# A change to a kernel

A Trainium2 kernel in raw Bass. Each change is traced through the code before it is run; then its result is given, and at the end why.

## The inputs

From the reference program:

~~~python
D_MODEL = 1024
BATCH = 1
SEQ = 256
DEPTH = 2
GRID_W = 64
CTX_LEN = 256
EPS = 1e-6
ROPE_THETA = 10000.0
Q_BLOCK = 128
D_MIX = D_MODEL
DA_HEADS = 4
DA_QK = 32
DA_V = 2 * DA_QK
DA_WIDTH = DA_HEADS * DA_V
DA_IN = 2 * DA_HEADS * 2 * DA_QK + DA_HEADS * DA_V
SSD_HEADS = 8
SSD_P = 64
SSD_INNER = SSD_HEADS * SSD_P
SSD_GROUPS = 2
SSD_STATE = 64
SSD_CONV = 3
SSD_CHUNK = 128
SSD_CONV_DIM = SSD_INNER + 2 * SSD_GROUPS * SSD_STATE
SSD_IN = SSD_INNER + SSD_CONV_DIM + 2 * SSD_HEADS
MLA_HEADS = 4
MLA_Q_RANK = 256
MLA_KV_RANK = 128
MLA_NOPE = 64
MLA_ROPE = 32
MLA_V = 64
MLA_WIDTH = MLA_HEADS * MLA_V
MLA_IN = MLA_Q_RANK + MLA_KV_RANK + MLA_ROPE
MLA_SCALE = (MLA_NOPE + MLA_ROPE) ** -0.5
IN_WIDTH = DA_IN + SSD_IN + MLA_IN
N_EXPERTS = 16
N_GROUPS = 4
TOP_K = 2
D_EXPERT = 512
kernel_name = 'hybrid_dit_diffattn_ssd_mla_moe'
~~~

The reference program's inputs, by name, type and shape:

~~~text
x: float32 [1, 256, 1024]
c: float32 [1, 1024]
ctx: float32 [1, 256, 1024]
c_ctx: float32 [1024]
norm_mix_g: float32 [2, 1024]
norm_ffn_g: float32 [2, 1024]
w_mod: float32 [2, 1024, 6144]
b_mod: float32 [2, 6144]
w_in: float32 [2, 1024, 2480]
w_out: float32 [2, 1024, 1024]
da_lambda: float32 [2, 4, 32]
da_subln_g: float32 [2, 64]
ssd_conv_w: float32 [2, 3, 768]
ssd_conv_b: float32 [2, 768]
ssd_dt_bias: float32 [2, 2, 8]
ssd_a_log: float32 [2, 2, 8]
ssd_d: float32 [2, 8]
ssd_norm_g: float32 [2, 512]
mla_q_norm_g: float32 [2, 256]
mla_kv_norm_g: float32 [2, 128]
mla_w_uq: float32 [2, 256, 384]
mla_w_ukv: float32 [2, 128, 512]
router_w: float32 [1024, 16]
router_bias: float32 [16]
exp_w_gate: float32 [2, 16, 1024, 512]
exp_w_up: float32 [2, 16, 1024, 512]
exp_w_down: float32 [2, 16, 512, 1024]
final_norm_g: float32 [1024]
~~~

## The kernel

This version passes the check below. Parts that the changes do not touch are left out, as marked.

~~~python
import math
from contextlib import ExitStack
import numpy as np
import concourse.bass as bass
from concourse import mybir
ALU = mybir.AluOpType
ACT = mybir.ActivationFunctionType
F32 = mybir.dt.float32
I32 = mybir.dt.int32
AX = mybir.AxisListType
P = 128
DM = 1024
KT = DM // P
NCTX, NLAT = 256, 256
T = NCTX + NLAT
TT = T // P
# ... lines 17 to 26 left out
NE, NG, DE = 16, 4, 512
# ... lines 28 to 35 left out
RING = 4
# ... lines 37 to 102 left out
def hybrid_dit_kernel(nc, consts, x, c, ctx, c_ctx, norm_mix_g, norm_ffn_g, w_mod, b_mod, w_in, w_out, da_lambda,
# ... lines 104 to 106 left out
    with ExitStack() as stack:
# ... lines 108 to 110 left out
        def S(name, layer=None):
            key = name if layer is None else f"{name}_{layer}"
            if key not in sems:
                sems[key] = stack.enter_context(nc.semaphore(key))
            return sems[key]
        FIRST_T = [0, 2]
# ... lines 117 to 121 left out
        h = sb("h", P, KT, T)
        u = sb("u", P, KT, T)
# ... lines 124 to 126 left out
        cond = sb("cond", P, KT, 32)
        modrow = sb("modrow", P, 512)
        mod = sb("mod", P, DEPTH, 48, 2)
        gain = sb("gain", P, DEPTH, 2, KT, 2)
        wuq = sb("wuq", P, 2, DA_H * HD)
        wukv = sb("wukv", P, 512)
        rw = sb("rw", P, KT, NE)
        rstd = sb("rstd", P, T)
        small = sb("small", P, 64)
# ... lines 136 to 164 left out
        y_acc = take(512)
# ... lines 166 to 192 left out
        squares = take(KT * T, 0).rearrange("p (k t) -> p k t", t=T)
        u_rows = [nc.dram_tensor(f"u_rows{l}", (T - P * FIRST_T[l], DM), F32, kind="Internal").ap() for l in range(DEPTH)]
        y_rows = [nc.dram_tensor(f"y_rows{l}", (2 * T, DM), F32, kind="Internal").ap() for l in range(DEPTH)]
        ps = stack.enter_context(nc.psum_tensor("ps", [P, 8, 512], F32))
# ... lines 197 to 204 left out
        after = [("in", 1, n, 0) for n in ("x", "bcv", "dtm", "qk", "z")] + [("out", 1, n, 0) for n in range(2)]
        second = len(chunks) + NE * PER_EXPERT
        moe_base.append(second + len(after))
        ring_at = {k: i for i, k in enumerate(chunks)}
        ring_at.update({k: second + i for i, k in enumerate(after)})
# ... lines 210 to 217 left out
        def squares_of(name):
            return squares if name.endswith("ffn") else u
        NORMS = ["0mix", "0ffn", "1mix", "1ffn", "final"]
        eights = {n: 8 * i for i, n in enumerate(NORMS)}
        ready_base = dict(zip(NORMS, (0, 16, 32, 48, 56)))
        units0 = len(attention_units(0))
        def ut_count(layer, t, half):
            return 2 * (TT * layer + t - FIRST_T[layer]) + half
        entry = {}
        released = {}
        filled, evacuated = S("bank_filled"), S("bank_evacuated")
# ... lines 229 to 249 left out
        def _(pe):
# ... lines 251 to 254 left out
            def open_bank(name):
                i = len(entry)
                entry[name] = i
                if i >= 2:
                    pe.wait_ge(evacuated, i - 1)
                return ps[:, i % 2, :]
            def close_bank(last):
                last.then_inc(filled, 1)
            def read_back(name):
                pe.wait_ge(evacuated, entry[name] + 1)
            def tr(dst, src):
                n = src.shape[0]
                return nc.tensor.transpose(dst, src, ident[0:n, 0:n])
            def modulation(part):
# ... lines 269 to 271 left out
                if kk == 4:
                    pe.wait_ge(S("modrow_ready"), group + 1)
                    for s in range(4):
                        last = tr(bank[:, P * s:P * s + P], modrow[:, P * s:P * s + P])
# ... lines 276 to 293 left out
            def mean_square(name, ready, src, n, c0):
                bank = open_bank(name)
                for k in range(n):
                    pe.wait_ge(ready[0], ready[1] + k + 1)
                    last = nc.tensor.matmul(bank[:, 0:T - c0], ones_mean[:, :], src[:, k, c0:T], start=(k == 0),
                                            stop=(k == n - 1))
                close_bank(last)
            def norm_mean(name, c0):
                pe.wait_ge(S("squares_summed"), NORMS.index(name) + 1)
                bank = open_bank(f"ms{name}")
                close_bank(nc.tensor.matmul(bank[:, 0:T - c0], ones_mean[:, :], rstd[:, c0:T], start=True, stop=True))
            def feature_major(name, w, n, c0, ready=None, width=P, row=0):
                bank = open_bank(name)
                for k in range(KT):
                    if ready is not None:
                        pe.wait_ge(S("u_ready"), ready + 2 * (k + 1))
                    last = nc.tensor.matmul(bank[row:row + width, 0:T - c0], w[:, k, n:n + width], u[:, k, c0:T],
                                            start=(k == 0), stop=(k == KT - 1))
                close_bank(last)
            def token_major(name, w, n, width, tiles):
                bank = open_bank(name)
                for i, t in enumerate(tiles):
                    for k in range(KT):
                        last = nc.tensor.matmul(bank[:, i * width:(i + 1) * width], u[:, k, P * t:P * t + P],
                                                w[:, k, n:n + width], start=(k == 0), stop=(k == KT - 1))
                close_bank(last)
            def in_chunk(l, n):
                width = 432 if n == "dtm" else 512
                w = wait_chunk(("in", l, n, 0))
                return w[:, 0:KT * width].rearrange("p (k n) -> p k n", n=width)
            def free_chunk(key, name):
                released[ring_at[key]] = (filled, entry[name] + 1)
            def project(l):
                first = FIRST_T[l]
                w = in_chunk(l, "x")
                for m in range(4):
                    feature_major(f"xbc{l}{m}", w, P * m, 0, ready_base[f"{l}mix"] if m == 0 else None)
# ... lines 331 to 351 left out
            def latents_mean(l):
                c0 = P * FIRST_T[l]
                mean_square(f"cqms{l}", (S("latent_sq"), 3 * l), latent_sq, 2, c0)
                mean_square(f"ckvms{l}", (S("latent_sq"), 3 * l + 2), latent_sq[:, 2:3, :], 1, 0)
            def latents_up(l):
                c0 = P * FIRST_T[l]
                pe.wait_ge(S("wu_landed"), 32 * (l + 1))
                pe.wait_ge(S("latent_normed"), 3 * l + 3)
                for hh in range(DA_H):
                    bank = open_bank(f"qm{l}{hh}")
                    for m in range(2):
                        last = nc.tensor.matmul(bank[0:HD, 0:T - c0], wuq[:, m, HD * hh:HD * hh + HD],
                                                latent[:, m, c0:T], start=(m == 0), stop=(m == 1))
                    close_bank(last)
                for hh in range(DA_H):
                    bank = open_bank(f"km{l}{hh}")
                    close_bank(nc.tensor.matmul(bank[0:NOPE, :], wukv[:, P * hh:P * hh + NOPE], latent[:, 2, :],
                                                start=True, stop=True))
                wv = wukv[:, :].rearrange("p (h n) -> p h n", n=P)[:, :, NOPE:P]
                for i in range(2):
                    bank = open_bank(f"vm{l}{i}")
# ... lines 373 to 377 left out
                    close_bank(last)
            def rotate(l):
                for m in range(4):
                    if m == 2 and l == 0:
                        project_z(l, TT - 1)
                    read_back(f"qk{l}{m}")
                    bank = open_bank(f"qkrot{l}{m}")
                    close_bank(nc.tensor.matmul(bank[:, 0:NLAT], cst[:, C_ROT:C_ROT + P], qk[:, m, NCTX:T],
                                                start=True, stop=True))
                for hh in range(DA_H):
                    read_back(f"qm{l}{hh}")
                    bank = open_bank(f"qmrot{l}{hh}")
                    close_bank(nc.tensor.matmul(bank[0:HD, 0:NLAT], cst[0:HD, C_MROT:C_MROT + HD],
                                                qm[0:HD, hh, NCTX:T], start=True, stop=True))
                read_back(f"kr{l}")
                bank = open_bank(f"krrot{l}")
                close_bank(nc.tensor.matmul(bank[NOPE:HD, 0:NLAT],
                                            cst[NOPE:HD, C_ROT + NOPE:C_ROT + HD], km[NOPE:HD, 0, NCTX:T],
                                            start=True, stop=True))
            def scan_start(l):
                pe.wait_ge(S("xbc_ready"), 6 * l + 6)
                for t in range(TT):
                    bank = open_bank(f"xs{l}{t}")
                    for m in range(4):
                        last = tr(bank[:, P * m:P * m + P], xbc[:, m, P * t:P * t + P])
                    close_bank(last)
                bank = open_bank(f"btok{l}")
                for t in range(TT):
                    last = tr(bank[:, P * t:P * t + P], xbc[:, 4, P * t:P * t + P])
                close_bank(last)
                pe.wait_ge(S("da_ready"), l + 1)
                bank = open_bank(f"cum{l}")
# ... lines 410 to 412 left out
                close_bank(nc.tensor.matmul(bank[:, 64:128], ones[:, :], sc[:, 2, :], start=True, stop=True))
            def scan_states(l):
                read_back(f"btok{l}")
                for n, (d, t, _) in enumerate(state_steps(l)):
                    pe.wait_ge(S("xde_ready", l), n + 1)
                    bank = open_bank(f"state{l}{n}")
# ... lines 419 to 421 left out
                    close_bank(last)
                    if z_after(l, n) is not None:
                        project_z(l, z_after(l, n))
            def scan_tiles(l):
                first = FIRST_T[l]
                for i, t in enumerate(range(first, TT)):
                    for g in range(2):
                        bank = open_bank(f"cb{l}{t}{g}")
# ... lines 430 to 432 left out
                        close_bank(last)
# ... lines 434 to 438 left out
                        for b in range(2):
                            last = nc.tensor.matmul(ps[:, 2 + b, :], ones[:, :],
                                                    ew[:, d, 4 * b:4 * b + 4, :].rearrange("p h i -> p (h i)"),
                                                    start=True, stop=True)
                        last.then_inc(S("rows_cast", l), 1)
                        spare(3 - d)
                    if i == 0:
                        pe.wait_ge(S("states_done"), l + 1)
                    else:
                        pe.wait_ge(S("y_banks_read", l), i)
                    for d in range(2):
                        pe.wait_ge(S("w_ready", l), 2 * i + d + 1)
                        for hh in range(SSD_H):
                            last = nc.tensor.matmul(ps[:, 4, 64 * hh:64 * hh + 64], ew[:, d, hh, :],
                                                    xdt[:, d, 64 * hh:64 * hh + 64], start=(d == 0 and hh == 0),
                                                    stop=(d == 1 and hh == 7), skip_group_check=True)
                        for g in range(2):
                            r = slice(64 * g, 64 * g + 64)
                            last = nc.tensor.matmul(ps[:, 5 + g, 256 * d:256 * d + 256], xbc[r, 5, P * t:P * t + P],
                                                    state[r, d, t, :], start=True, stop=True)
                    last.then_inc(S("y_summed", l), 1)
                    if i > 0:
# ... lines 461 to 467 stand in the diff
                for m in range(4):
                    last = tr(bank[:, P * m:P * m + P], y_acc[:, P * m:P * m + P])
                close_bank(last)
            def attention(l):
# ... lines 472 to 479 stand in the diff
                            pe.wait_ge(S("exp_done"), before + s - 1)
                        pair = 2 + 2 * (s % 2)
                        if kind == "da":
                            r0 = 64 * (hh % 2)
                            for m in range(2):
                                r = slice(r0 + 32 * m, r0 + 32 * m + 32)
                                last = nc.tensor.matmul(ps[:, pair + m, 0:nk], qk[r, hh // 2, P * t:P * t + P],
                                                        qk[r, 2 + hh // 2, 0:nk], start=True, stop=True)
                        else:
                            last = nc.tensor.matmul(ps[:, pair, 0:nk], qm[0:HD, hh, P * t:P * t + P],
                                                    km[0:HD, hh, 0:nk], start=True, stop=True)
                        last.then_inc(S("scores_done"), 1)
                    n = s - 2
                    if 0 <= n < len(units):
                        kind, t, hh, nk = units[n]
                        if kind == "da":
                            pe.wait_ge(S("mixed"), before // 2 + sum(1 for x in units[:n + 1] if x[0] == "da"))
                        else:
                            pe.wait_ge(S("exp_done"), before + n + 1)
                        if n >= 2:
                            pe.wait_ge(S("probs_t_ready"), before + n - 1)
                        for k in range(nk // P):
                            last = tr(ps[:, 6 + n % 2, P * k:P * k + P], probs[:, n % 3, 0, P * k:P * k + P])
# ... lines 503 to 512 left out
                            last = nc.tensor.matmul(ps[:, g % 2, 64 * hh:64 * hh + 64], probs_t[:, n % 2, k, :],
                                                    v[:, k, 64 * hh:64 * hh + 64], start=(k == 0),
                                                    stop=(k == nk // P - 1))
                        last.then_inc(S("heads_done"), 1)
                    g = head_part(s, LAG_TURN)
                    if g is not None:
                        pe.wait_ge(S("o_ready"), groups_before + g + 1)
                        for m in range(2):
                            last = tr(ps[:, g % 2, 256 + P * m:256 + P * m + P],
                                      o_sb[:, units[DA_H * g][0] == "ml", P * m:P * m + P])
                        last.then_inc(S("o_turned"), 1)
            def out_projection(l):
                c0 = P * FIRST_T[l]
                pe.wait_ge(S("o_placed"), (units0 * l + len(attention_units(l))) // DA_H)
                for n in range(2):
                    w = wait_chunk(("out", l, n, 0)).rearrange("p (k n) -> p k n", n=512)
                    for m in range(4):
                        name = f"mix{l}{4 * n + m}"
                        bank = open_bank(name)
                        for k in range(KT):
                            last = nc.tensor.matmul(bank[:, 0:T - c0], w[:, k, P * m:P * m + P], u[:, k, c0:T],
                                                    start=(k == 0), stop=(k == KT - 1))
# ... lines 535 to 547 stand in the diff
                    for half in range(2):
                        n = ut_count(l, t, half)
                        if n >= 2:
                            pe.wait_ge(S("ut_taken"), n - 1)
                        for m in range(4):
                            last = tr(ps[:, 2 + half, P * m:P * m + P], u[:, 4 * half + m, P * t:P * t + P])
                        last.then_inc(S("ut_turned"), 1)
            def places(l):
                tiles = range(FIRST_T[l], TT)
                pe.wait_ge(S("chosen_ready"), l + 1)
                bank = open_bank(f"places{l}")
                chosen = rt[:, 11, :, :]
                for t in tiles:
                    for t2 in range(FIRST_T[l], t):
                        nc.tensor.matmul(bank[:, NE * t:NE * t + NE], ones[:, :], chosen[:, t2, :],
                                         start=(t2 == FIRST_T[l]), stop=False)
                    nc.tensor.matmul(bank[:, NE * t:NE * t + NE], tri[0], chosen[:, t, :],
                                     start=(t == FIRST_T[l]), stop=True)
                for t in tiles:
                    last = nc.tensor.matmul(bank[:, NE * TT:NE * TT + NE], ones[:, :], chosen[:, t, :],
                                            start=(t == FIRST_T[l]), stop=(t == TT - 1))
                close_bank(last)
            def experts(l):
                base, tiles = moe_base[l], range(FIRST_T[l], TT)
# ... lines 572 to 574 left out
                with pe.Fori(0, n_more + 1) as p:
                    with pe.Fori(0, NE // GROUP) as q:
                        for j in range(GROUP):
                            for i, t in enumerate(tiles):
# ... lines 579 to 591 left out
                    def turn_x(q, n, half):
# ... lines 593 to 597 left out
                        for m in range(4):
                            k = 4 * half + m
                            last = tr(ps[:, 4, P * m:P * m + P], x_slots[:, n % GATHERS, P * k:P * k + P])
                        last.then_inc(S("x_turned", l), 1)
                    def project_up(q, n, kind):
# ... lines 603 to 605 left out
                        for k in range(KT):
                            last = nc.tensor.matmul(ps[:, 2 * (n % 2) + kind, :], x_t[:, n % 2, k, :], w[:, k, :],
                                                    start=(k == 0), stop=(k == KT - 1))
# ... lines 609 to 618 left out
                    def turn_hidden(q, n):
                        pe.wait_ge(S("hid_ready", l), p * NE + q * GROUP + (n + 1))
                        for f in range(4):
                            last = tr(ps[:, 5, P * f:P * f + P], hid[:, P * f:P * f + P])
# ... lines 623 to 645 left out
            def add_experts(l):
                tiles = range(FIRST_T[l], TT)
                pe.wait_ge(S("y_combined", l), len(tiles))
                for m in range(KT):
                    bank = open_bank(f"y{l}{m}")
                    for t in tiles:
                        last = tr(bank[:, P * t:P * t + P], y_tok[:, t, P * m:P * m + P])
                    close_bank(last)
            pe.wait_ge(S("const_landed"), 16 * (1 + n_vec_dmas))
            pe.wait_ge(S("ones_ready"), 2)
            bank = open_bank("vecs")
            for l in range(DEPTH):
                last = tr(bank[:, P * l:P * l + NVECS[l]], vecrows[0:NVECS[l], l, :])
            close_bank(last)
            for t in range(TT):
                pe.wait_ge(S("tokens_landed", t), 16)
                for half in range(2):
                    bank = open_bank(f"h{t}{half}")
                    for m in range(4):
                        last = tr(bank[:, P * m:P * m + P], tok[:, t, 512 * half + P * m:512 * half + P * m + P])
                    close_bank(last)
            for l in range(DEPTH):
# ... lines 668 to 686 left out
                c0 = P * FIRST_T[l]
                norm_mean(f"{l}ffn", c0)
# ... lines 689 to 694 left out
            for t in (2, 3):
                for half in range(2):
                    bank = open_bank(f"out{t}{half}")
                    for m in range(4):
                        k = 4 * half + m
                        pe.wait_ge(S("u_ready"), ready_base["final"] + k + 1)
                        last = tr(bank[:, P * m:P * m + P], u[:, k, P * t:P * t + P])
                    close_bank(last)
        @block.vector
        def _(dve):
            step = Tally(S("vector_step"))
            read = Tally(evacuated)
            def link(ins):
                dve.wait_ge(step.sem, step.by(ins))
            def claim(name):
                assert read.n == entry[name], (name, read.n, entry[name])
                dve.wait_ge(filled, read.n + 1)
                return ps[:, read.n % 2, :]
            def emptied(ins):
                read.by(ins)
# ... lines 715 to 717 left out
            tt, ts, stt = v.tensor_tensor, v.tensor_scalar, v.scalar_tensor_tensor
            def modulation(part):
# ... lines 720 to 732 left out
                if g != 1:
                    n, at_v = (0, V_GMIX) if g == 0 else (1, V_GFFN)
                    scale = mod[:, l, 8:16, :] if g == 0 else mod[:, l, 32:40, :]
                    stt(gain[:, l, n, :, :], scale, 1.0,
                        vec[:, l, at_v:at_v + KT].unsqueeze(2).to_broadcast([P, KT, 2]), ALU.add,
# ... lines 738 to 743 left out
            def add_square(name, c0, k):
# ... lines 745 to 748 left out
                ins = tt(rstd[:, c0:T], sq[:, 0, c0:T] if k == 1 else rstd[:, c0:T], sq[:, k, c0:T], ALU.add)
                if k < KT - 1:
# ... lines 751 to 753 left out
            def norm(name, c0):
                bank = claim(f"ms{name}")
                emptied(ts(rstd[:, c0:T], bank[:, 0:T - c0], EPS, None, ALU.add))
# ... lines 757 to 759 left out
                for k in range(KT):
                    tt(u[:, k, c0:T], h[:, k, c0:T], rstd[:, c0:T], ALU.mult).then_inc(S("u_scaled"), 1)
            def project(l):
                first = FIRST_T[l]
                for m in range(6):
                    bank = claim(f"xbc{l}{m}").rearrange("p (s t) -> p s t", s=2)
# ... lines 766 to 769 left out
                    emptied(stt(acc[:, :, 0:255], bank[:, :, 1:256], w[:, 2:3], acc[:, :, 0:255], ALU.mult, ALU.add))
                for i in range(2):
                    emptied(v.tensor_copy(v_da[:, 2 * i:2 * i + 2, :],
                                          claim(f"v{l}{i}").rearrange("p (t n) -> p t n", n=256)))
                bank = claim(f"dt{l}")[:, 0:64].rearrange("p (t d h) -> p d t h", t=TT, d=2)
                emptied(tt(sc[:, 0, :].rearrange("p (d t h) -> p d t h", d=2, t=TT), bank,
                           bcast[:, l, B_DTB:B_DTB + 16].rearrange("p (d h) -> p d h", d=2).unsqueeze(2)
                           .to_broadcast([P, 2, TT, SSD_H]), ALU.add))
                for m in range(3):
                    emptied(v.tensor_copy(latent[:, m, :], claim(f"lat{l}{m}")))
                emptied(v.tensor_copy(km[NOPE:HD, 0, :], claim(f"kr{l}")[NOPE:HD, :]))
            def take_qk(l, m):
                c0 = 0 if m >= 2 or l == 0 else NCTX
                emptied(v.tensor_copy(qk[:, m, c0:T], claim(f"qk{l}{m}")[:, 0:T - c0]))
            def take_z(l, t):
                emptied(v.tensor_copy(z[:, t, :], claim(f"z{l}{t}")))
            def latents_mean(l):
                c0 = P * FIRST_T[l]
                bank = claim(f"cqms{l}")
                emptied(ts(r_lat[:, 0, c0:T], bank[:, 0:T - c0], DM / QR, EPS, ALU.mult, ALU.add))
                bank = claim(f"ckvms{l}")
                emptied(ts(r_lat[:, 1, :], bank, DM / KVR, EPS, ALU.mult, ALU.add))
            def latents_norm(l):
                c0 = P * FIRST_T[l]
                dve.wait_ge(S("r_lat_ready"), 2 * l + 2)
                for m in range(3):
                    g = vec[:, l, V_QG + m:V_QG + m + 1]
                    cc = c0 if m < 2 else 0
                    stt(latent[:, m, cc:T], latent[:, m, cc:T], g, r_lat[:, m // 2, cc:T], ALU.mult,
                        ALU.mult).then_inc(S("latent_normed"), 1)
            def latents_up(l):
                c0 = P * FIRST_T[l]
                for hh in range(DA_H):
                    emptied(v.tensor_copy(qm[0:HD, hh, c0:T], claim(f"qm{l}{hh}")[0:HD, 0:T - c0]))
                for hh in range(DA_H):
                    emptied(v.tensor_copy(km[0:NOPE, hh, :], claim(f"km{l}{hh}")[0:NOPE, :]))
                for i in range(2):
                    emptied(v.tensor_copy(v_ml[:, 2 * i:2 * i + 2, :],
                                          claim(f"vm{l}{i}").rearrange("p (t n) -> p t n", n=256)))
            def rope(dst, bank, cos, sin, r):
                emptied(tt(rope_tmp[r, :], bank[r, 0:NLAT], sin[r, :], ALU.mult))
# ... lines 811 to 813 left out
            def rotate(l):
                cos, sin = cst[:, C_COS:C_COS + NLAT], cst[:, C_SIN:C_SIN + NLAT]
                for m in range(4):
                    if m == 2 and l == 0:
                        take_z(l, TT - 1)
                    rope(qk[:, m, NCTX:T], claim(f"qkrot{l}{m}"), cos, sin, slice(0, P))
                for hh in range(DA_H):
                    rope(qm[0:HD, hh, NCTX:T], claim(f"qmrot{l}{hh}"), cst[:, C_MCOS:C_MCOS + NLAT],
                         cst[:, C_MSIN:C_MSIN + NLAT], slice(0, HD))
                rope(km[NOPE:HD, 0, NCTX:T], claim(f"krrot{l}"), cos, sin, slice(NOPE, HD))
# ... lines 824 to 827 left out
            def steps_one(l):
                dve.wait_ge(S("dt_exp"), 2 * l + 1)
                ts(sc[:, 3, :], sc[:, 2, :], 1.0, None, ALU.add).then_inc(S("dt_u"), 1)
            def steps_end(l):
                dve.wait_ge(S("dt_u"), l + 1)
                link(ts(sc[:, 4, :], sc[:, 3, :], 1.0, None, ALU.is_equal))
# ... lines 834 to 847 left out
            def scan_start(l):
                for t in range(TT):
                    emptied(v.tensor_copy(xbc[:, 0:4, P * t:P * t + P],
                                          claim(f"xs{l}{t}").rearrange("p (m n) -> p m n", n=P)))
                emptied(v.tensor_copy(b_tok, claim(f"btok{l}").rearrange("p (t n) -> p t n", n=P)))
                bank = claim(f"cum{l}")
                emptied(v.tensor_copy(sc[:, 8:10, :], bank[:, 0:128].rearrange("p (a n) -> p a n", n=64)))
                own_read()
                tt(sc[:, 10, :], sc[:, 9, :], sc[:, 8, :], ALU.subtract).then_inc(S("cum_ready"), 1)
            def scan_states(l):
# ... lines 858 to 863 left out
                for n, (d, t, nxt) in enumerate(state_steps(l)):
                    bank = claim(f"state{l}{n}")
# ... lines 866 to 870 left out
                                  dec.unsqueeze(2).to_broadcast([64, 4, 64]), ALU.mult)
                    link(last)
                    emptied(tt(state[:, d, nxt, :], state[:, d, nxt, :], bank[:, 0:256], ALU.add))
                    own_read()
                    if z_after(l, n) is not None:
                        take_z(l, z_after(l, n))
                dve.sem_inc(S("states_done"), 1)
            def scan_tiles(l):
                first = FIRST_T[l]
                for i, t in enumerate(range(first, TT)):
                    if i:
                        dve.wait_ge(S("w_ready", l), 2 * i)
                    for g in range(2):
                        bank = claim(f"cb{l}{t}{g}")
                        for d in range(2):
                            last = tt(gm[:, d, g, :], bank[:, 0:P], tri[d], ALU.mult)
                        emptied(last)
                    for d in range(2):
                        n = 2 * i + d
                        dve.wait_ge(S("rows_cast", l), n + 1)
                        for hh in range(SSD_H):
                            last = ts(ew[:, d, hh, :], ps[:, 2 + hh // 4, P * (hh % 4):P * (hh % 4) + P],
# ... lines 893 to 898 stand in the diff
                    spare(1)
                    dve.wait_ge(S("y_summed", l), i + 1)
                    for d, dst in ((1, y_two), (0, y_acc)):
                        last = tt(dst.rearrange("p (g h n) -> p g h n", g=2, h=4),
                                  ps[:, 5:7, 256 * d:256 * d + 256].rearrange("p g (h n) -> p g h n", h=4),
                                  sc[:, 3, 32 * d + 8 * t:32 * d + 8 * t + 8].rearrange("p (g h) -> p g h", g=2)
                                  .unsqueeze(3).to_broadcast([P, 2, 4, SSD_P]), ALU.mult)
                    link(last)
                    link(tt(y_acc, y_acc, y_two, ALU.add))
                    tt(y_acc, y_acc, ps[:, 4, :], ALU.add).then_inc(S("y_banks_read", l), 1)
                    dve.wait_ge(S("y_banks_read", l), i + 1)
                    dve.wait_ge(S("skip_ready", l), i + 1)
# ... lines 911 to 921 stand in the diff
                    last = ts(u[:, 2 + m, P * t:P * t + P], bank[:, P * m:P * m + P],
                              vec[:, l, V_SSDG + m:V_SSDG + m + 1], None, ALU.mult)
                emptied(last)
            def lam(l):
                lv = bcast[:, l, B_LAM:B_LAM + 128].rearrange("p (a b n) -> p a b n", a=2, b=2)
                link(tt(o_sq[:, 0:64].rearrange("p (a n) -> p a n", a=2), lv[:, :, 0, :], lv[:, :, 1, :], ALU.mult))
                v.tensor_reduce(small[:, 4:6], o_sq[:, 0:64].rearrange("p (a n) -> p a n", a=2), AX.X,
                                ALU.add).then_inc(S("lam_sums"), 1)
                dve.wait_ge(S("lam_exp"), l + 1)
                link(tt(small[:, 8:9], small[:, 7:8], small[:, 6:7], ALU.subtract))
                link(ts(small[:, 8:9], small[:, 8:9], lam_init(l), None, ALU.subtract))
            def attention(l):
                units = attention_units(l)
# ... lines 935 to 940 stand in the diff
                        pair = 2 + 2 * (s % 2)
                        dve.wait_ge(S("scores_done"), units0 * l + s + 1)
                        link(v.tensor_reduce(mx[:, s, 0:nm], ps[:, pair:pair + nm, 0:nk], AX.X, ALU.max))
                        ts(nb[:, s, 0:nm], mx[:, s, 0:nm], -(DA_SCALE if kind == "da" else MLA_SCALE), None,
                           ALU.mult).then_inc(S("max_ready"), 1)
                    n = s - 1
                    if 0 <= n < len(units):
                        kind, t, hh, nk = units[n]
                        dve.wait_ge(S("exp_done"), units0 * l + n + 1)
                        if kind == "da":
                            link(v.reciprocal(rr[:, n, :], rs[:, n, :]))
                            link(tt(rr[:, n, 1:2], rr[:, n, 1:2], small[:, 8:9], ALU.mult))
                            link(ts(probs[:, n % 3, 1, 0:nk], probs[:, n % 3, 1, 0:nk], rr[:, n, 1:2], None, ALU.mult))
                            stt(probs[:, n % 3, 0, 0:nk], probs[:, n % 3, 0, 0:nk], rr[:, n, 0:1],
                                probs[:, n % 3, 1, 0:nk], ALU.mult, ALU.add).then_inc(S("mixed"), 1)
                        else:
                            link(v.reciprocal(rr[:, n, 0:1], rs[:, n, 0:1]))
                    for lag, part in ((LAG_OUT, take_out), (LAG_NORM, norm_out), (LAG_PLACE, place_out)):
                        g = head_part(s, lag)
                        if g is not None and DA_H * g < len(units):
                            part(l, g)
            def take_out(l, g):
# ... lines 963 to 969 left out
                else:
# ... lines 971 to 973 left out
                    v.tensor_reduce(small[:, 12:16], sq, AX.X, ALU.add).then_inc(S("o_squared"), 1)
            def norm_out(l, g):
                kind, t, _, _ = attention_units(l)[DA_H * g]
                if kind == "da":
                    ob = o_sb[:, 0, :].rearrange("p (h n) -> p h n", n=DA_V)
                    dve.wait_ge(S("o_rstd"), units0 // 8 * l + t - FIRST_T[l] + 1)
                    tt(ob, ob, small[:, 12:16].unsqueeze(2).to_broadcast([P, DA_H, DA_V]),
                       ALU.mult).then_inc(S("o_ready"), 1)
            def place_out(l, g):
                kind, t, _, _ = attention_units(l)[DA_H * g]
                dve.wait_ge(S("o_turned"), units0 // DA_H * l + g + 1)
                bank = ps[:, g % 2, 256:512].rearrange("p (m n) -> p m n", n=P)
                if kind == "da":
                    ts(u[:, 0:2, P * t:P * t + P], bank, vec[:, l, V_SUBG:V_SUBG + 1], 1.0 - lam_init(l), ALU.mult,
                       ALU.mult).then_inc(S("o_placed"), 1)
                else:
                    v.tensor_copy(u[:, 6:8, P * t:P * t + P], bank).then_inc(S("o_placed"), 1)
            def residual(l, name, gate, norm_name, norm_c0):
                c0 = P * FIRST_T[l]
                for m in range(KT):
                    bank = claim(f"{name}{l}{m}")
                    off = c0 if name == "mix" else 0
                    for s in range(c0 // NCTX, 2):
                        a = NCTX * s
                        last = stt(h[:, m, a:a + NCTX], bank[:, a - off:a - off + NCTX],
                                   mod[:, l, gate + m, s:s + 1], h[:, m, a:a + NCTX], ALU.mult, ALU.add)
                    emptied(last)
                    if m:
                        add_square(norm_name, norm_c0, m - 1)
                add_square(norm_name, norm_c0, KT - 1)
            def router(l):
                f = FIRST_T[l]
                lg, aff, sel, pair, w1, w2, w3, oh1, oh2, sm, key, msk = (rt[:, s, f:TT, :] for s in range(12))
# ... lines 1007 to 1012 stand in the diff
                link(ts(aff, aff, 1.0, None, ALU.add))
                link(v.reciprocal(aff, aff))
                link(tt(sel, aff, bcast[:, l, B_RB:B_RB + NE].unsqueeze(1).to_broadcast([P, n, NE]), ALU.add))
                s4 = g4(sel)
                pr = pair.rearrange("p t (g e) -> p t g e", g=NG)
                pr2 = w1.rearrange("p t (g e) -> p t g e", g=NG)
                for t in range(n):
                    tt(pr[:, t, :, 0:3], s4[:, t, :, 0:3], s4[:, t, :, 1:4], ALU.add)
                    tt(pr2[:, t, :, 0:2], s4[:, t, :, 0:2], s4[:, t, :, 2:4], ALU.add)
                    link(tt(pr[:, t, :, 3:4], s4[:, t, :, 0:1], s4[:, t, :, 3:4], ALU.add))
                    link(tt(pr[:, t, :, 0:2], pr[:, t, :, 0:2], pr2[:, t, :, 0:2], ALU.max))
                gs = w2[:, :, 0:4]
                gb = w2[:, :, 4:5]
                gk = w2[:, :, 8:12]
                link(v.tensor_reduce(gs, pr, AX.X, ALU.max))
                link(v.tensor_reduce(gb, gs, AX.X, ALU.max))
                link(tt(gk, gs, gb.to_broadcast([P, n, 4]), ALU.is_equal))
                link(tt(gk, gk, cst[:, C_PG:C_PG + NG].unsqueeze(1).to_broadcast([P, n, 4]), ALU.mult))
                link(v.tensor_reduce(gb, gk, AX.X, ALU.max))
                link(tt(gk, gk, gb.to_broadcast([P, n, 4]), ALU.is_equal))
                for t in range(n):
                    last = v.tensor_copy(g4(msk)[:, t], gk[:, t, :].unsqueeze(2).to_broadcast([P, NG, 4]))
                link(last)
                link(tt(sm, sel, msk, ALU.mult))
                link(ts(msk, msk, -1.0, 1e30, ALU.add, ALU.mult))
# ... lines 1038 to 1054 left out
                ts(vl[:, :, :, 0], tok_id, -float(NOWHERE + P * f), None, ALU.add)
                link(ts(key, oh2, float(T), -float(NOWHERE), ALU.mult, ALU.add))
                link(tt(vl[:, :, :, 1], key, tok_id, ALU.add))
                bank = claim(f"places{l}")
                ps_pl = bank[:, 0:TT * NE].rearrange("p (t e) -> p t e", e=NE)[:, f:TT, :]
                link(tt(pos[:, f:TT, :], ps_pl, msk, ALU.mult))
                emptied(v.tensor_reduce(small[:, 24:25], bank[:, NE * TT:NE * TT + NE], AX.X, ALU.max))
                link(ts(pos[:, f:TT, :], pos[:, f:TT, :], -1.0, None, ALU.add))
                own_read()
                link(ts(small[:, 25:26], small[:, 24:25], float(P), None, ALU.is_gt))
                for k in range(2, n):
                    link(stt(small[:, 25:26], small[:, 24:25], float(k * P), small[:, 25:26], ALU.is_gt, ALU.add))
                v.tensor_copy(passes[:, l:l + 1], small[:, 25:26]).then_inc(S("passes_ready"), 1)
            def experts(l):
                tiles = range(FIRST_T[l], TT)
# ... lines 1070 to 1074 left out
                with dve.Fori(0, n_more + 1) as p:
                    dve.wait_ge(S("scatters_ended", l), p * (NE + 1) + 1)
                    alone(dve)
                    with dve.Fori(0, NE // GROUP) as q:
                        for j in range(GROUP):
                            for i, t in enumerate(tiles):
                                ts(onehot[:, j * nt + i, :], iota, pos[:, t, bass.ds(q * GROUP + j, 1)], None,
# ... lines 1082 to 1085 left out
                        ts(row_in[:, here], sums[:, :, 0], float(NOWHERE), None, ALU.add)
                        ts(row_out[:, here], sums[:, :, 1], float(NOWHERE), None, ALU.add)
                        v.tensor_copy(gate_list[:, here], sums[:, :, 2]).then_inc(S("lists_ready", l), 1)
                    ts(pos[:, FIRST_T[l]:TT, :], pos[:, FIRST_T[l]:TT, :], -float(P), None,
# ... lines 1090 to 1095 left out
                    def scale(q, n):
                        dve.wait_ge(S("down_done", l), p * NE + q * GROUP + (n + 1))
                        dve.wait_ge(S("scatters_ended", l), p * (NE + 1) + q * GROUP + (n + 1))
                        ts(y_slots[:, n % 2, :].rearrange("p (b n) -> p b n", b=2), ps[:, 6:8, :],
# ... lines 1100 to 1114 left out
            v.memset(small[:, 20:21], EPS)
            link(v.memset(cond[:, :, :], 0.0))
            bank = claim("vecs")
            for l in range(DEPTH):
                last = v.tensor_copy(vec[:, l, 0:NVECS[l]], bank[:, P * l:P * l + NVECS[l]])
            emptied(last)
            own_read()
            dve.wait_ge(S("cond_exp"), 1)
            link(ts(small[:, 32:48], small[:, 32:48], 1.0, None, ALU.add))
            link(v.reciprocal(small[:, 32:48], small[:, 32:48]))
            tt(cond[:, :, 0:2].rearrange("p k c -> p c k"), vec[:, 0, V_CCTX:V_CCTX + 16].rearrange(
                "p (c k) -> p c k", c=2), small[:, 32:48].rearrange("p (c k) -> p c k", c=2),
               ALU.mult).then_inc(S("cond_ready"), 1)
            for t in range(TT):
                for half in range(2):
                    emptied(v.tensor_copy(h[:, 4 * half:4 * half + 4, P * t:P * t + P],
                                          claim(f"h{t}{half}").rearrange("p (m n) -> p m n", n=P)))
            for k in range(KT):
                add_square("0mix", 0, k)
            dve.wait_ge(S("bcast_landed"), 16 * n_bcast_dmas)
            for l in range(DEPTH):
# ... lines 1136 to 1152 left out
                residual(l, "mix", 16, f"{l}ffn", P * FIRST_T[l])
                norm(f"{l}ffn", P * FIRST_T[l])
# ... lines 1155 to 1159 left out
            for t in (2, 3):
                for half in range(2):
                    emptied(v.tensor_copy(tok[:, t, 512 * half:512 * half + 512], claim(f"out{t}{half}")))
        @block.scalar
        def _(act):
# ... lines 1165 to 1168 left out
            def wait_evac(name):
                act.wait_ge(evacuated, entry[name] + 1)
# ... lines 1171 to 1173 left out
            def norm(name, c0, source, gains, shifts):
                for k in range(KT):
                    wait_evac("h31" if source is None else f"{source}{k}")
                    a(squares_of(name)[:, k, c0:T], h[:, k, c0:T], ACT.Square).then_inc(S("squares"), 1)
                wait_evac(f"ms{name}")
                rsqrt(rstd[:, c0:T], rstd[:, c0:T], S("rstd_ready"))
                if gains is not None:
                    act.wait_ge(S("gain_ready"), gains[0])
                for k in range(KT):
                    act.wait_ge(S("u_scaled"), eights[name] + k + 1)
                    if gains is None:
                        a(u[:, k, c0:T], u[:, k, c0:T], ACT.Identity,
                          scale=vec[:, 0, V_FING + k:V_FING + k + 1]).then_inc(S("u_ready"), 1)
                    else:
                        for s in range(c0 // NCTX, 2):
                            cols = u[:, k, NCTX * s:NCTX * s + NCTX]
                            a(cols, cols, ACT.Identity, scale=gains[1][:, k, s:s + 1],
                              bias=shifts[:, k, s:s + 1]).then_inc(S("u_ready"), 1)
            def project(l):
                for m in range(6):
                    act.wait_ge(filled, entry[f"xbc{l}{m}"] + 1)
                    a(xbc[:, m, :], ps[:, entry[f"xbc{l}{m}"] % 2, :], ACT.Identity,
# ... lines 1196 to 1203 left out
            def latents_mean(l):
                c0 = P * FIRST_T[l]
                wait_evac(f"cqms{l}")
                rsqrt(r_lat[:, 0, c0:T], r_lat[:, 0, c0:T], S("r_lat_ready"))
# ... lines 1208 to 1215 left out
            def scan(l):
# ... lines 1217 to 1221 left out
                a(z[:, FIRST_T[l]:TT, :], z[:, FIRST_T[l]:TT, :], ACT.Silu).then_inc(S("z_ready"), 1)
                for i in range(TT - FIRST_T[l]):
# ... lines 1224 to 1226 left out
                    act.wait_ge(S("y_gated", l), i + 1)
                    link(a(y_two, y_acc, ACT.Square, accum_out=small[:, 1:2]))
                    rsqrt(small[:, 0:1], small[:, 1:2], S("y_squared", l), 1.0 / SSD_INNER, small[:, 20:21])
            def attention(l):
# ... lines 1231 to 1233 left out
                a(small[:, 6:8], small[:, 4:6], ACT.Exp).then_inc(S("lam_exp"), 1)
                for s in range(len(units) - DA_H + LAG_OUT + 1):
# ... lines 1236 to 1256 left out
                    if g is not None and units[DA_H * g][0] == "da":
                        t = units[DA_H * g][1]
                        act.wait_ge(S("o_squared"), units0 // 8 * l + t - FIRST_T[l] + 1)
                        rsqrt(small[:, 12:16], small[:, 12:16], S("o_rstd"), 1.0 / DA_V, small[:, 20:21])
            def experts(l):
                f = FIRST_T[l]
# ... lines 1263 to 1306 left out
                for t in range(f, TT):
                    for k, dst in enumerate((y_tok, y_tok2)):
# ... lines 1309 to 1317 left out
            a(small[:, 32:48], vec[:, 0, V_CCTX:V_CCTX + 16], ACT.Exp, scale=-1.0).then_inc(S("cond_exp"), 1)
            for dst, src in bcast_loads:
                act.dma_start(dst, src).then_inc(S("bcast_landed"), 16)
            act.dma_start(rw[:, :, :], router_w.rearrange("(k p) e -> p k e", p=P)).then_inc(S("bcast_landed"), 16)
            load_up(0)
            gain_count = {(0, 0): 1, (0, 1): 2, (1, 0): 3, (1, 1): 4}
            for l in range(DEPTH):
# ... lines 1325 to 1332 left out
                norm(f"{l}ffn", P * FIRST_T[l], f"mix{l}", (gain_count[(l, 1)], gain[:, l, 1]), mod[:, l, 24:32, :])
# ... lines 1334 to 1336 left out
        def _(pool):
# ... lines 1338 to 1344 left out
            def experts(l):
                pool.sem_inc(S("scatters_ended", l), 1)
                pool.wait_ge(S("ut_taken"), ut_count(l, TT - 1, 1) + 1)
                g.dma_start(u_rows[l][P * (TT - 1 - FIRST_T[l]):P * (TT - FIRST_T[l]), :],
# ... lines 1349 to 1351 left out
                pool.wait_ge(S("u_stored", l), 16 * (TT - FIRST_T[l] - 1))
                pool.wait_ge(S("scattered", l), 16)
                with pool.Fori(0, n_more + 1) as p:
                    def gather(q, n):
# ... lines 1356 to 1364 left out
                        g.indirect_dma_start(x_slots[:, n % GATHERS, :], None, u_rows[l],
                                             bass.IndirectOffsetOnAxis(ap=row_in_now[:, k:k + 1], axis=0),
                                             bounds_check=P * (TT - FIRST_T[l]) - 1, oob_is_err=False).then_inc(
# ... lines 1368 to 1393 left out
            for l in range(DEPTH):
                first = FIRST_T[l]
                pool.wait_ge(S("to_end_ready"), l + 1)
                for n, (d, t, _) in enumerate(state_steps(l)):
                    if n >= 2:
                        pool.wait_ge(filled, entry[f"state{l}{n - 2}"] + 1)
# ... lines 1400 to 1402 left out
                for i, t in enumerate(range(first, TT)):
# ... lines 1404 to 1409 left out
                    for d in range(2):
                        if i == 0:
                            pool.wait_ge(filled, entry[f"state{l}{len(state_steps(l)) - 1}"] + 1)
                        last = g.tensor_tensor(xdt[:, d, :].rearrange("p (m a n) -> p m a n", m=4, a=2), xs(t),
                                               xb(sc[:, 1, 32 * d + 8 * t:32 * d + 8 * t + 8]), ALU.mult)
                    if i:
                        pool.wait_ge(S("y_gated", l), i)
                    g.tensor_tensor(y_skip.rearrange("p (m a n) -> p m a n", m=4, a=2), xs(t),
                                    xb(bcast[:, l, B_D:B_D + 8]), ALU.mult).then_inc(S("skip_ready", l), 1)
                    pool.wait_ge(evacuated, entry[f"cb{l}{t}1"] + 1)
# ... lines 1420 to 1428 left out
        def _(sp):
            def chunk_source(key):
# ... lines 1431 to 1440 left out
                return [(KT * width, w[:, :, col:col + width], 0, width)]
# ... lines 1442 to 1447 left out
            def experts(l):
# ... lines 1449 to 1467 left out
                def one_pass(p):
                    first = RING + 2
                    for c in range(RING, first):
                        wait_reader(c, p, 0)
                        send(c, 0)
                    with sp.Fori(0, STEPS) as q:
                        for c in range(first, first + per):
                            wait_reader(c, p, q)
                            send(c, q)
                    for c in range(first + STEPS * per, total):
# ... lines 1478 to 1495 left out
            for i, key in enumerate(chunks):
                load(i, key)
            experts(0)
            for i, key in enumerate(after):
                load(second + i, key)
            experts(1)
            for t in (2, 3):
                for half in range(2):
                    sp.wait_ge(evacuated, entry[f"out{t}{half}"] + 1)
# ... lines 1505 to 1525 left out
~~~

## The check

Each version is built for the chip and then run in the instruction-level simulator with its race detector on. The run must end, and the outputs must be finite and agree with the reference within bounds. A version can fail by a data race, a semaphore race, a deadlock, NaN or inf, wrong values, a read of memory that it has not written, or a refusal by the build. The simulator fills memory that was never written with NaN and refuses most reads of bytes that still belong to an earlier tile.

## Change 1, to the kernel above

~~~diff
--- before.py
+++ after.py
@@ -461,7 +461,6 @@
                         y_transposes(l, t - 1, i)
                     spare(1)
                 spare(1)
-                y_transposes(l, TT - 1, TT - first)
             def y_transposes(l, t, count):
                 pe.wait_ge(S("y_normed", l), count)
                 bank = open_bank(f"yT{l}{t}")
@@ -472,8 +471,11 @@
                 units = attention_units(l)
                 before, groups_before = units0 * l, units0 // DA_H * l
                 pe.wait_ge(S("roped"), l + 1)
-                pe.wait_ge(evacuated, len(entry))
                 for s in range(len(units) - DA_H + LAG_TURN + 1):
+                    if s == 2:
+                        y_transposes(l, TT - 1, TT - FIRST_T[l])
+                    if s == 3:
+                        pe.wait_ge(evacuated, len(entry))
                     if s < len(units):
                         kind, t, hh, nk = units[s]
                         if s >= 2:
@@ -535,13 +537,17 @@
                         close_bank(last)
                     free_chunk(("out", l, n, 0), name)
             def router(l):
+                c0 = P * FIRST_T[l]
+                bank = open_bank(f"logits_t{l}")
+                for k in range(KT):
+                    pe.wait_ge(S("u_ready"), ready_base[f"{l}ffn"] + (2 if l == 0 else 1) * (k + 1))
+                    last = nc.tensor.matmul(bank[0:NE, 0:T - c0], rw[:, k, :], u[:, k, c0:T], start=(k == 0),
+                                            stop=(k == KT - 1))
+                close_bank(last)
+                read_back(f"logits_t{l}")
                 bank = open_bank(f"logits{l}")
-                for i, t in enumerate(range(FIRST_T[l], TT)):
-                    for k in range(KT):
-                        if i == 0:
-                            pe.wait_ge(S("u_ready"), ready_base[f"{l}ffn"] + (2 if l == 0 else 1) * (k + 1))
-                        last = nc.tensor.matmul(bank[:, NE * t:NE * t + NE], u[:, k, P * t:P * t + P], rw[:, k, :],
-                                                start=(k == 0), stop=(k == KT - 1))
+                for t in range(FIRST_T[l], TT):
+                    last = tr(bank[:, NE * t:NE * t + NE], rstd[0:NE, P * t:P * t + P])
                 close_bank(last)
             def to_rows(l):
                 for t in range(FIRST_T[l], TT):
@@ -893,6 +899,8 @@
                                       sc[:, 8, 32 * d + 8 * t + hh:32 * d + 8 * t + hh + 1], 0.0, ALU.subtract,
                                       ALU.min)
                         last.then_inc(S("decay_clamped", l), 1)
+                        if i and d == 0:
+                            y_norm(l, t - 1)
                         spare(3 - d)
                     if i:
                         y_turned(l, t - 1)
@@ -911,11 +919,13 @@
                     link(tt(y_acc, y_acc, y_skip, ALU.add))
                     dve.wait_ge(S("z_ready"), l + 1)
                     tt(y_acc, y_acc, z[:, t, :], ALU.mult).then_inc(S("y_gated", l), 1)
-                    dve.wait_ge(S("y_gated", l), i + 1)
-                    dve.wait_ge(S("y_squared", l), i + 1)
-                    ts(y_acc, y_acc, small[:, 0:1], None, ALU.mult).then_inc(S("y_normed", l), 1)
                 spare(1)
-                y_turned(l, TT - 1)
+                y_norm(l, TT - 1)
+            def y_norm(l, t):
+                i = t - FIRST_T[l]
+                dve.wait_ge(S("y_gated", l), i + 1)
+                dve.wait_ge(S("y_squared", l), i + 1)
+                ts(y_acc, y_acc, small[:, 0:1], None, ALU.mult).then_inc(S("y_normed", l), 1)
             def y_turned(l, t):
                 bank = claim(f"yT{l}{t}")
                 for m in range(4):
@@ -935,6 +945,8 @@
                 mx, nb, rs, rr = (stats[:, s] for s in range(4))
                 lam(l)
                 for s in range(len(units) - DA_H + LAG_PLACE + 1):
+                    if s == 2:
+                        y_turned(l, TT - 1)
                     if s < len(units):
                         kind, t, hh, nk = units[s]
                         nm = 2 if kind == "da" else 1
@@ -1007,6 +1019,7 @@
                 n = TT - f
                 def g4(ap):
                     return ap.rearrange("p t (g e) -> p t g e", g=NG)
+                emptied(v.tensor_copy(rstd[0:NE, P * f:T], claim(f"logits_t{l}")[0:NE, 0:T - P * f]))
                 bank = claim(f"logits{l}")[:, 0:TT * NE].rearrange("p (t e) -> p t e", e=NE)[:, f:TT, :]
                 emptied(v.tensor_copy(lg, bank))
                 dve.wait_ge(S("logits_exp"), l + 1)
~~~

### Trace

1. Hunks in diff order.
 - PE `scan_tiles`: the closing `y_transposes(l, TT - 1, ...)` is removed (bank 0 or 1, waits `y_normed`).
 - PE `attention`: `pe.wait_ge(evacuated, len(entry))` moves from before the loop to s == 3. The last `y_transposes` now runs at s == 2.
 - PE `router`: logits are formed expert-major in a new entry `logits_t{l}`, read back through `rstd[0:NE, ...]`, then transposed into `logits{l}`.
 - DVE `scan_tiles`: `y_norm(l, t - 1)` now sits after the d == 0 clamps of the next tile. The final `y_turned` is replaced by `y_norm(l, TT - 1)`.
 - DVE `attention`: `y_turned(l, TT - 1)` runs at s == 2.
 - DVE `router`: one new copy goes from `logits_t` to `rstd[0:NE, P*f:T]`.

2. The first removed block takes waits with it. Before the change, PE reached attention only after `pe.wait_ge(S("y_normed", l), TT - first)` and after all banks were evacuated. `y_normed` for the last tile comes on DVE after the last tile's reads of `ps[:, 5:7, ...]` and `ps[:, 4, :]`. Those waits therefore also ordered attention's writes to banks 2 to 7 behind the scan's readers. Each of those banks now needs its own line.

3. Banks 2 and 3 at s = 0: `pair = 2 + 2 * (s % 2)` is 2. The last DVE readers are the clamps `ts(ew[:, d, hh, :], ps[:, 2 + hh // 4, ...])`, which end in `decay_clamped`. PE waited `w_ready` at `2 * i + d + 1` for both d before its last y matmuls. The producer of `w_ready` is among the unprinted lines, but it works on `ew` once that has been clamped. No fault is shown here.

4. Banks 4 and 5 at s = 1: `pair` is 4. A "da" unit writes `ps[:, 4, 0:nk]` and `ps[:, 5, 0:nk]`; the other kind writes `ps[:, 4, 0:nk]`. Which wait holds this write behind the last scan tile's readers?
 - The guard in the loop is `if s >= 2:` with `exp_done`, so s = 1 does not take it.
 - The `y_transposes` call with its `y_normed` wait comes at s == 2, one trip late. The `evacuated` wait comes at s == 3, two trips late.
 - Inside the scan, `pe.wait_ge(S("y_banks_read", l), i)` runs before tile i's matmuls and covers tile i-1. For layer 0, the last tile i = 3 waits for 3. Nothing on PE waits for 4. For layer 1, i = 1 waits for 1, and nothing waits for 2.

5. Could another PE wait between the last `y_summed` increment and s = 1 imply those reads?
 - `y_transposes(l, t - 1, i)` waits `y_normed` >= i, the previous tile, which DVE raised before it reached tile i's `y_summed` wait.
 - Its `open_bank` needs only the evacuation of the entry two back. The `spare(1)` calls behind it open at most later entries. If each opens one, the last needs yT(t-1) evacuated, and DVE does that in `y_turned(l, t - 1)` before waiting for `y_summed`.
 - `modrow_ready` appears in a modulation part. Its DVE side precedes in the same sequence of spares, and the body of `spare` is unprinted. For any final spare, the matching DVE spare that would follow the y reads is the one after the loop, and PE issues its half before that.
 - `roped` >= l + 1 belongs to `rotate`. With l == 0, `rotate` also takes z for tile TT-1, which ACT's `Silu` on `z` needs before `z_ready`. `rotate` therefore precedes the scan tiles on DVE. The exact line that raises `roped` is unprinted, but its place in the flow is before the scan tiles.
 None of these covers the last tile's reads.

6. Run by hand for layer 1, tiles 2 and 3, last i = 1.
 - PE writes bank 4 and banks 5 and 6, then increments `y_summed` to 2. It transposes yT(2) once `y_normed` >= 1, then goes through its spares.
 - It then issues unit 0's scores into banks 2 and 3, and unit 1's scores into bank 4 and, for "da", bank 5.
 - DVE must first see yT(2) filled, which PE does only after that `y_summed` increment. It runs the four `ts` copies of `y_turned`, then spare, then `dve.wait_ge(S("y_summed", l), 2)`.
 - After that it reads `ps[:, 5:7, 256:512]`, `ps[:, 5:7, 0:256]`, two linked adds, and `ps[:, 4, :]`.
 The PE queue can therefore be writing bank 4 with scores before DVE has read the y sum there. Start flags overwrite the data. The Trainium skill's PSUM page says a TensorE write and a VectorE access on one bank and quadrant at once raise a collision and are not arbitrated. Here even the order of write and read is open.

7. Bank 6 at s = 2: the probs transposes write `ps[:, 6 + n % 2, ...]` after `y_transposes` in the same trip. That call waits the last `y_normed`, which DVE issues after its reads, having itself waited on `y_gated`. This bank is ordered.

8. Banks 0 and 1: the printed transposes of probs start at n = s - 2, so the head matmuls that use them belong to a later trip. The wait at s == 3 covers yT's bank if the first head is at s >= 3. The line fixing that lag is left out.

9. Deadlock at the new positions? PE at s == 2 needs `y_normed`, raised before DVE enters attention. DVE's `y_turned` at s == 2 needs the filled entry, which PE issues before any wait on DVE's s = 2 work. `open_bank` there needs only older entries. The s == 3 wait needs yT evacuated, which DVE does at its s == 2. No cycle.

10. Deferred `y_norm` inside the scan: `y_two` is rewritten by DVE for tile i only after `y_norm` waited `y_squared` >= i. `y_acc` is rewritten after `y_turned` claimed the filled yT. The norm precedes both. Whether `y_acc` shares arena bytes with attention buffers lies in unprinted lines.

11. Router: lhsT `rw[:, k, :]` is [128, 16] and rhs has T - c0 columns, so the output is [16, <=512], one bank. The DVE copy fills `rstd[0:16, P*f:T]`, `read_back` waits for it, and `tr` uses `ident[0:16, 0:16]`. DVE's earlier uses of `rstd` in `norm` precede `u_ready`, and PE waits for all eight k. Claims go `logits_t` then `logits`, matching the entries. Operands are legal and the values equal the old logits.

12. Weighing: the router and the norm's deferral close on printed waits. The s = 1 scores into banks 4 and 5 have lost the only wait that put them behind DVE's last y reads, in both layers, on every schedule as far as ordering goes. Wrong values may follow from the overwritten y sum, but the unordered access is met first. The forecast is a data race on PSUM.

Verdict before the run: it fails with a data race (chance of passing: 7 in 100).

### Result

The version failed with a data race.

~~~text
PsumBankConflict: PSUM bank conflict (core 0): PE WRITE(ps) and the earlier DVE READ(ps) both use PSUM bank 5, partitions 0-31, and nothing orders them: the earlier instruction is DVE instruction #271 and engine PE is only synchronized with DVE instructions through #269.
Prior Instruction I-4098 : DVE TensorTensor out=[dt.float32@arena_set+19456:[[21760, 128], [1, 512]]] in=[dt.float32@ps_set+2560:[[4096, 128], [512, 2], [1, 256]], dt.float32@arena_set+21208:[[21760, 128], [1, 8], [0, 64]]] op=AluOpType.mult  update:S[vector_step]++1
Current Instruction I-882 :  PE Matmult out=[dt.float32@ps_set+2560:[[4096, 128], [1, 256]]] in=[dt.float32@arena_set+2096128:[[21760, 32], [1, 256]], dt.float32@arena_set+2095104:[[21760, 32], [1, 128]]] start_tensor_calc=True stop_tensor_calc=True tile_size=(32, 128) tile_position=(96, 0)  update:S[scores_done]++1
~~~

## Trying a fix

Steps 4 to 6 found this fault: DVE #271 is the multiply reading `ps[:, 5:7, 0:256]`, and PE I-882 writes the "da" scores of s == 1 into bank 5. PE is synchronized only through DVE #269. `y_banks_read` at `TT - FIRST_T[l]` supplies the missing order.

~~~diff
--- before.py
+++ after.py
@@ -473,4 +473,6 @@
                 pe.wait_ge(S("roped"), l + 1)
                 for s in range(len(units) - DA_H + LAG_TURN + 1):
+                    if s == 1:
+                        pe.wait_ge(S("y_banks_read", l), TT - FIRST_T[l])
                     if s == 2:
                         y_transposes(l, TT - 1, TT - FIRST_T[l])
~~~

DVE raises `y_banks_read` on its last read of bank 4, behind the reads of banks 5 and 6, reaching 4 in layer 0 and 2 in layer 1. PE has then issued everything those reads need, so no cycle appears. The remaining risk is unprinted: arena bytes of `y_acc` may be shared with attention buffers written before the transposes at s == 2, or the first heads may come too early. The printed orders favour a pass. Chance of passing: 82 in 100.

The patched version passed the check.

The pass confirms that waiting at s == 1 for `y_banks_read` removes the race, and that neither the risk named for the arena bytes of `y_acc` nor that for the first heads, both resting on left-out lines, stops the check. It does not prove any hunk alone, and the patched version was not run on a chip. The patch cures the fault. It gives up only the overlap of the s == 1 scores with the last y reads; unit 0's scores stay free.

## Why change 1 failed

The rule, from the message and the Trainium skill's PSUM page, is that two engines' accesses to one PSUM bank and quadrant must be ordered.

Before the change, the closing `y_transposes` wait on `y_normed` and `pe.wait_ge(evacuated, len(entry))` both stood ahead of the attention loop and covered these reads.

A run on the chip could go wrong: where the two accesses overlap in time, the skill gives an unarbitrated `PSUM_COLLISION` with wrong reads, and the scores could overwrite unread sums.

The trace in hindsight. Steps 4 to 6 decided it and reached the real cause.

Step 6 is false in "two linked adds": before the read of `ps[:, 4, :]` the code links the d = 0 multiply and then one add, `link(tt(y_acc, y_acc, y_two, ALU.add))`.

Step 12 is false in "the only wait": two waits went, `y_normed` in the closing `y_transposes` and the early `evacuated` wait; either covered these reads.

Step 5 rested on the unprinted `spare` body and the raiser of `roped`. The message settles that doubt for the race it reports. Steps 3, 8 and 10 also leaned on left-out lines. The run of the patched version met no fault at their places, nor a deadlock at those in step 9. The message names no layer, so the race was not shown for each layer on its own.

To carry over. When a wait that stood before a software-pipelined loop is removed or moved to a later trip, list the PSUM banks that each trip it no longer precedes touches. For each bank, find what orders those accesses behind the last accesses of the other engines to it.
